# RMS statistics by split float32r matmuls, and a reordered per-layer-embedding tail

A Trainium2 kernel in Tile, reviewed for correctness before it was run.

## The reference

~~~python
import jax, jax.numpy as jnp
from jax import lax
import numpy as np
D_MODEL = 1024
BATCH = 1
SEQ = 512
DEPTH = 1
D_RNN = D_MODEL
RNN_BLOCKS = 16
RNN_BLOCK_W = D_RNN // RNN_BLOCKS
CONV_W = 4
LRU_C = 8.0
HEAD_DIM = 64
N_Q_HEADS = D_MODEL // HEAD_DIM
N_KV_HEADS = 4
GQA_GROUP = N_Q_HEADS // N_KV_HEADS
WINDOW = 128
ATTN_BLOCK = WINDOW
ROPE_THETA = 10000.0
Q_W = N_Q_HEADS * HEAD_DIM
KV_W = N_KV_HEADS * HEAD_DIM
D_FF = 4 * D_MODEL
PLE_DIM = 256
NORM_EPS = 1e-6
IN_WIDTHS = [D_RNN, D_RNN, Q_W, KV_W, KV_W, D_MODEL, D_MODEL]
IN_TOTAL = int(sum(IN_WIDTHS))
SPLIT_IDX = [int(v) for v in np.cumsum(IN_WIDTHS)[:-1]]
kernel_name = 'hybrid_rglru_swa_sink_gated_block'
def _rmsnorm(t, g):
    tf = t.astype(jnp.float32)
    y = tf * lax.rsqrt(jnp.mean(tf * tf, axis=-1, keepdims=True) + NORM_EPS)
    return (y * g.astype(jnp.float32)).astype(t.dtype)
def _rope_tables(S):
    inv = ROPE_THETA ** (-jnp.arange(0, HEAD_DIM, 2, dtype=jnp.float32) / HEAD_DIM)
    ang = jnp.arange(S, dtype=jnp.float32)[:, None] * inv[None, :]
    return jnp.cos(ang), jnp.sin(ang)
def _rope(t, cos, sin):
    tf = t.astype(jnp.float32)
    t1, t2 = jnp.split(tf, 2, axis=-1)
    c = cos[None, :, None, :]
    s = sin[None, :, None, :]
    return jnp.concatenate([t1 * c - t2 * s, t2 * c + t1 * s], axis=-1).astype(t.dtype)
def _causal_conv(t, w, b):
    S = t.shape[1]
    tp = jnp.pad(t, ((0, 0), (CONV_W - 1, 0), (0, 0)))
    out = b + tp[:, 0:S] * w[0]
    for j in range(1, CONV_W):
        out = out + tp[:, j:j + S] * w[j]
    return out
def _rg_lru(xc, w_rg, b_rg, w_ig, b_ig, lam):
    B, S, _ = xc.shape
    xb = xc.reshape(B, S, RNN_BLOCKS, RNN_BLOCK_W)
    r = jax.nn.sigmoid(jnp.einsum('bshi,hij->bshj', xb, w_rg).reshape(B, S, D_RNN) + b_rg)
    i = jax.nn.sigmoid(jnp.einsum('bshi,hij->bshj', xb, w_ig).reshape(B, S, D_RNN) + b_ig)
    log_a = -LRU_C * r.astype(jnp.float32) * jax.nn.softplus(-lam.astype(jnp.float32))
    a = jnp.exp(log_a)
    mult = jnp.sqrt(-jnp.expm1(2.0 * log_a))
    bterm = mult * (i * xc).astype(jnp.float32)
    def combine(left, right):
        a1, b1 = left
        a2, b2 = right
        return a1 * a2, a2 * b1 + b2
    _, h = lax.associative_scan(combine, (a, bterm), axis=1)
    return h.astype(xc.dtype)
def _sliding_window_attention(q, k, v, q_gain, k_gain, sinks, cos, sin):
    B, S, _ = q.shape
    NB = S // ATTN_BLOCK
    q = _rope(_rmsnorm(q.reshape(B, S, N_Q_HEADS, HEAD_DIM), q_gain), cos, sin)
    k = _rope(_rmsnorm(k.reshape(B, S, N_KV_HEADS, HEAD_DIM), k_gain), cos, sin)
    v = v.reshape(B, S, N_KV_HEADS, HEAD_DIM)
    qb = q.reshape(B, NB, ATTN_BLOCK, N_KV_HEADS, GQA_GROUP, HEAD_DIM)
    def band(t):
        tb = t.reshape(B, NB, ATTN_BLOCK, N_KV_HEADS, HEAD_DIM)
        prev = jnp.pad(tb[:, :-1], ((0, 0), (1, 0), (0, 0), (0, 0), (0, 0)))
        return jnp.concatenate([prev, tb], axis=2)
    kb = band(k)
    vb = band(v)
    s = jnp.einsum('bnqkgd,bnckd->bnkgqc', qb, kb).astype(jnp.float32) * (HEAD_DIM ** -0.5)
    qi = jnp.arange(ATTN_BLOCK)[:, None]
    ci = jnp.arange(2 * ATTN_BLOCK)[None, :]
    diff = ATTN_BLOCK + qi - ci
    blk = jnp.arange(NB)[:, None, None]
    valid = (diff >= 0) & (diff < WINDOW) & ((blk - 1) * ATTN_BLOCK + ci >= 0)
    s = jnp.where(valid[None, :, None, None, :, :], s, -jnp.inf)
    sink = sinks.astype(jnp.float32).reshape(N_KV_HEADS, GQA_GROUP)[None, None, :, :, None, None]
    m = jnp.maximum(jnp.max(s, axis=-1, keepdims=True), sink)
    e = jnp.exp(s - m)
    probs = e / (jnp.sum(e, axis=-1, keepdims=True) + jnp.exp(sink - m))
    o = jnp.einsum('bnkgqc,bnckd->bnqkgd', probs.astype(v.dtype), vb)
    return o.reshape(B, S, Q_W)
def setup_inputs(seed: int = 0) -> dict:
    key = jax.random.key(seed)
    ks = jax.random.split(key, 24)
    f32 = jnp.float32
    L = DEPTH
    def nrm(k, shape, scale):
        return jax.random.normal(k, shape, f32) * scale
    u = jax.random.uniform(ks[10], (L, D_RNN), f32, minval=0.9, maxval=0.999)
    s_a = u ** (1.0 / LRU_C)
    lru_lambda = jnp.log(s_a) - jnp.log1p(-s_a)
    return {
        'x': nrm(ks[0], (BATCH, SEQ, D_MODEL), 1.0),
        'p': nrm(ks[1], (DEPTH, BATCH, SEQ, PLE_DIM), 1.0),
        'g_mix': 1.0 + nrm(ks[2], (L, D_MODEL), 0.02),
        'w_in': nrm(ks[3], (L, D_MODEL, IN_TOTAL), D_MODEL ** -0.5),
        'conv_w': nrm(ks[4], (L, CONV_W, D_RNN), CONV_W ** -0.5),
        'conv_b': nrm(ks[5], (L, D_RNN), 0.01),
        'w_rg': nrm(ks[6], (L, RNN_BLOCKS, RNN_BLOCK_W, RNN_BLOCK_W), RNN_BLOCK_W ** -0.5),
        'b_rg': nrm(ks[7], (L, D_RNN), 0.01),
        'w_ig': nrm(ks[8], (L, RNN_BLOCKS, RNN_BLOCK_W, RNN_BLOCK_W), RNN_BLOCK_W ** -0.5),
        'b_ig': nrm(ks[9], (L, D_RNN), 0.01),
        'lru_lambda': lru_lambda,
        'w_rnn_proj': nrm(ks[11], (L, D_RNN, D_MODEL), D_RNN ** -0.5),
        'q_gain': 1.0 + nrm(ks[12], (L, HEAD_DIM), 0.02),
        'k_gain': 1.0 + nrm(ks[13], (L, HEAD_DIM), 0.02),
        'sinks': nrm(ks[14], (L, N_Q_HEADS), 0.5),
        'w_attn_proj': nrm(ks[15], (L, Q_W, D_MODEL), Q_W ** -0.5),
        'w_out': nrm(ks[16], (L, D_MODEL, D_MODEL), D_MODEL ** -0.5),
        'g_mlp': 1.0 + nrm(ks[17], (L, D_MODEL), 0.02),
        'w_up': nrm(ks[18], (L, D_MODEL, D_FF), D_MODEL ** -0.5),
        'w_down': nrm(ks[19], (L, D_FF, D_MODEL), D_FF ** -0.5),
        'g_ple': 1.0 + nrm(ks[20], (L, D_MODEL), 0.02),
        'w_ple_gate': nrm(ks[21], (L, D_MODEL, D_MODEL), D_MODEL ** -0.5),
        'w_ple_proj': nrm(ks[22], (L, PLE_DIM, D_MODEL), PLE_DIM ** -0.5),
    }
def reference(x, p, g_mix, w_in, conv_w, conv_b, w_rg, b_rg, w_ig, b_ig, lru_lambda,
              w_rnn_proj, q_gain, k_gain, sinks, w_attn_proj, w_out, g_mlp, w_up, w_down,
              g_ple, w_ple_gate, w_ple_proj):
    S = x.shape[1]
    cos, sin = _rope_tables(S)
    for l in range(DEPTH):
        h = _rmsnorm(x, g_mix[l])
        z = h @ w_in[l]
        x_rnn, g_rnn, q, k, v, gate_a, gate_b = jnp.split(z, SPLIT_IDX, axis=-1)
        xc = _causal_conv(x_rnn, conv_w[l], conv_b[l])
        hr = _rg_lru(xc, w_rg[l], b_rg[l], w_ig[l], b_ig[l], lru_lambda[l])
        y_a = (hr * jax.nn.gelu(g_rnn)) @ w_rnn_proj[l]
        y_b = _sliding_window_attention(q, k, v, q_gain[l], k_gain[l], sinks[l], cos, sin) @ w_attn_proj[l]
        merged = jax.nn.sigmoid(gate_a) * y_a + jax.nn.sigmoid(gate_b) * y_b
        x = x + merged @ w_out[l]
        hm = _rmsnorm(x, g_mlp[l])
        x = x + jnp.square(jax.nn.relu(hm @ w_up[l])) @ w_down[l]
        e = p[l] @ w_ple_proj[l]
        x = x + e * jax.nn.sigmoid(_rmsnorm(x, g_ple[l]) @ w_ple_gate[l])
    return x
_drawn_inputs = setup_inputs
def setup_inputs(seed=0):
    import zlib
    import numpy as np
    out = dict(_drawn_inputs(seed))
    spreads = {}
    factors = {'g_mix': 7.687,
     'conv_b': 9.256,
     'b_rg': 57.987,
     'b_ig': 51.896,
     'q_gain': 8.0,
     'k_gain': 8.0,
     'sinks': 64.0,
     'g_mlp': 17.072,
     'g_ple': 200.0,
     'w_ple_gate': 29.144,
     'p': 8.0,
     'w_ple_proj': 8.0}
    for name, (base, spread) in spreads.items():
        noise = np.random.default_rng([zlib.crc32(name.encode()), seed]).standard_normal(out[name].shape)
        drawn = base * np.exp(spread * noise) if base else spread * noise
        out[name] = __import__('jax').numpy.asarray(drawn.astype(out[name].dtype))
    for name, factor in factors.items():
        out[name] = (out[name] * factor).astype(out[name].dtype)
    return out
~~~

## The kernel before

This version passed the check below.

~~~python
from contextlib import ExitStack
from functools import partial
import concourse.bass as bass
import concourse.tile as tile
from concourse import mybir
from concourse.masks import make_identity
from concourse._compat import with_exitstack
F32 = mybir.dt.float32
F32R = mybir.dt.float32r
AF = mybir.ActivationFunctionType
ALU = mybir.AluOpType
AX = mybir.AxisListType
PSUM = bass.MemoryType.PSUM
P = 128
S = 512
D = 1024
KC = D // P
HD = 64
NB = S // P
EPS = 1e-6
NEG = -3.0e38
U_QKV = 0
U_X = 12
U_GATE = 20
U_GB = 21
U_GA = 29
U_ATT = 37
U_G = 45
U_RNN = 53
U_OUT = 61
U_MLP = 69
U_PLE = 133
U_PG = 135
N_UNITS = 143
V_GMIX, V_GMLP, V_GPLE, V_CB, V_BRG, V_BIG, V_LAM, V_CW = 0, 8, 16, 24, 32, 40, 48, 56
N_VEC = 56 + 4 * 8
AHEAD = 3
F_BUFS = 24
W_BUFS = 4
N_WARM = 18
CUT = 6
LAG = 2
def weight_order():
    def run(u, n=KC):
        return list(range(u, u + n))
    o = run(U_QKV, 12) + run(U_GB) + run(U_GA)
    for m in range(KC + LAG):
        if m < KC:
            o.append(U_X + m)
        if m >= LAG:
            o.append(U_ATT + m - LAG)
    o += run(U_G) + run(U_RNN) + run(U_OUT) + run(U_MLP, 64) + run(U_PLE, 2) + run(U_PG)
    assert sorted(o + run(U_GATE, 1)) == list(range(N_UNITS))
    return o
@with_exitstack
def layer_kernel(ctx, tc, w_all, x_t, p_t, vecs, row, ctab, out_t):
    nc = tc.nc
    const = ctx.enter_context(tc.tile_pool(name="const", bufs=1))
    wp = ctx.enter_context(tc.tile_pool(name="wp", bufs=2))
    act = ctx.enter_context(tc.tile_pool(name="act", bufs=1))
    ps = ctx.enter_context(tc.tile_pool(name="ps", bufs=1, space=PSUM))
    E = mybir.EngineType
    ctx.enter_context(tc.manual_schedule(engines={E.PE, E.Activation, E.SP, E.Pool}))
    def rtile(name):
        return act.tile([P, 4, 2, S], F32R, tag="r", name=name, bufs=4)
    def rtiles(name):
        return [rtile(f"{name}{i}") for i in range(2)]
    def chunk(tiles, k):
        return tiles[k // 4][:, k % 4]
    def ftile(name):
        return act.tile([P, S], F32, tag="f", name=name, bufs=F_BUFS)
    def mm_ps(name):
        return ps.tile([P, S], F32, tag="mm", name=name, bufs=4)
    def tr_ps(name):
        return ps.tile([P, S], F32, tag="tr", name=name, bufs=2)
    order = weight_order()
    ready = {}
    def wissue(parts=1):
        u = order.pop(0)
        ready[u] = wsplit(u, wp, W_BUFS, parts)
    def wsplit(u, pool, bufs, parts=1):
        raw = wp.tile([P, 1024], F32, tag="wr", name=f"wr{u}", bufs=2)
        wh = pool.tile([P, 1024], F32R, tag="wh", name=f"wh{u}", bufs=bufs)
        wl = pool.tile([P, 1024], F32R, tag="wl", name=f"wl{u}", bufs=bufs)
        n = 1024 // parts
        cuts = [slice(i * n, (i + 1) * n) for i in range(parts)]
        for c in cuts:
            nc.sync.dma_start(raw[:, c], w_all[u][:, c])
        for c in cuts:
            nc.scalar.activation(wh[:, c], raw[:, c], AF.Copy)
            nc.vector.tensor_tensor(out=wl[:, c], in0=raw[:, c], in1=wh[:, c].bitcast(F32),
                                    op=ALU.subtract)
        return wh, wl
    def wload(u):
        while u not in ready or (order and len(ready) <= AHEAD):
            wissue()
        return ready.pop(u)
    def split(src, r):
        nc.scalar.activation(r[:, 0, :], src, AF.Copy)
        nc.vector.tensor_tensor(
            out=r[:, 1, :], in0=src, in1=r[:, 0, :].bitcast(F32), op=ALU.subtract
        )
    def split_scaled(src, scale, r):
        nc.scalar.activation(r[:, 0, :], src, AF.Copy, scale=scale)
        nc.vector.scalar_tensor_tensor(
            out=r[:, 1, :], in0=src, scalar=scale, in1=r[:, 0, :].bitcast(F32),
            op0=ALU.mult, op1=ALU.subtract,
        )
    def mm3(out, ah, al, bh, bl, start, stop):
        nc.tensor.matmul(out, ah, bh, start=start, stop=False)
        nc.tensor.matmul(out, ah, bl, start=False, stop=False)
        nc.tensor.matmul(out, al, bh, start=False, stop=stop)
    def proj(out, w, acts, ks=range(KC), kcs=KC, w0=0, t=slice(0, S)):
        wh, wl = w
        for k in ks:
            c = slice(w0 + k * P, w0 + (k + 1) * P)
            a = chunk(acts, k)
            mm3(out, wh[:, c], wl[:, c], a[:, 0, t], a[:, 1, t], k == 0, k == kcs - 1)
    vec = const.tile([P, N_VEC], F32, name="vec")
    nc.scalar.dma_start(vec, vecs)
    tab = const.tile([P, 768], F32, name="tab")
    rowb = const.tile([P, 144], F32, name="rowb")
    sinkb, qg, kg = rowb[:, 0:16], rowb[:, 16:80], rowb[:, 80:144]
    cosv = tab[:, 0:128].rearrange("p (n d) -> p n d", d=32)
    sinv = tab[:, 128:256].rearrange("p (n d) -> p n d", d=32)
    neg, after = tab[:, 256:384], tab[:, 384:512]
    keep = tab[:, 512:640], tab[:, 640:768]
    ident = const.tile([P, P], F32, name="ident")
    make_identity(nc, ident)
    ones = const.tile([P, P], F32, name="ones")
    nc.gpsimd.memset(ones, 1.0)
    mhalf = const.tile([P, 16], F32, name="mhalf")
    nc.gpsimd.memset(mhalf, -0.5)
    def col(v, m):
        return vec[:, v + m : v + m + 1]
    def rms_bcast(sqacc, name):
        pb = tr_ps(f"pb_{name}")
        nc.tensor.matmul(pb, ones, sqacc, start=True, stop=True)
        ms = ftile(f"ms_{name}")
        nc.vector.tensor_scalar(out=ms, in0=pb, scalar1=1.0 / D, scalar2=EPS,
                                op0=ALU.mult, op1=ALU.add)
        y = act.tile([P, S], F32, tag="rb", name=f"rb_{name}", bufs=1)
        nc.scalar.activation(y, ms, AF.Abs_reciprocal_sqrt)
        t = ftile(f"nt_{name}")
        nc.vector.tensor_tensor(out=t, in0=y, in1=y, op=ALU.mult)
        nc.vector.tensor_tensor(out=t, in0=t, in1=ms, op=ALU.mult)
        nc.vector.tensor_scalar(out=t, in0=t, scalar1=-0.5, scalar2=1.5,
                                op0=ALU.mult, op1=ALU.add)
        nc.vector.tensor_tensor(out=y, in0=y, in1=t, op=ALU.mult)
        return y
    def warm_up():
        pw = tr_ps("pw")
        for _ in range(N_WARM):
            nc.tensor.matmul(pw[:, 0:P], ident, ident, start=True, stop=True)
    def sq_accumulate(src, acc, first, name):
        t = acc if first else ftile(f"sq_{name}")
        nc.scalar.activation(t, src, AF.Square)
        if not first:
            nc.gpsimd.tensor_tensor(out=acc, in0=acc, in1=t, op=ALU.add)
    xg = rtiles("xg")
    sqx = ftile("sqx")
    warm_up()
    xs = []
    for k in range(KC):
        xs.append(ftile(f"x{k}"))
        nc.sync.dma_start(xs[k], x_t[k * P : (k + 1) * P, :])
        split_scaled(xs[k], col(V_GMIX, k), chunk(xg, k))
        if k % 2 == 0 and k < 6:
            wissue(2 if k == 0 else 1)
    for k in range(KC):
        sq_accumulate(xs[k], sqx, k == 0, f"x{k}")
    nc.sync.dma_start(rowb, row.broadcast_to([P, 144]))
    nc.sync.dma_start(tab, ctab)
    att_scope = ExitStack()
    att = att_scope.enter_context(tc.tile_pool(name="att", bufs=1))
    kt = [att.tile([P, 4, S], F32R, name=f"kt{i}") for i in range(2)]
    vt = att.tile([P, NB, 256], F32, name="vt")
    def qkv_group(grp, name, after=()):
        banks = [mm_ps(f"{name}{n}") for n in range(NB)]
        for kp in range(4):
            wh, wl = wload(U_QKV + grp * 4 + kp)
            for kk in range(2):
                k = 2 * kp + kk
                c = slice(kk * S, (kk + 1) * S)
                a = chunk(xg, k)
                for n in range(NB):
                    t = slice(n * P, (n + 1) * P)
                    mm3(banks[n], a[:, 0, t], a[:, 1, t], wh[:, c], wl[:, c],
                        k == 0, k == KC - 1)
            if kp < len(after):
                after[kp]()
        return banks
    msx = const.tile([P, NB], F32, name="msx")
    rtok = const.tile([P, NB], F32, name="rtok")
    e64 = const.tile([P, NB], F32, name="e64")
    def token_stats():
        ptk = tr_ps("ptk")
        for n in range(NB):
            nc.tensor.matmul(ptk[:, 2 * n : 2 * n + 2], sqx[:, n * P : (n + 1) * P],
                             ones[:, 0:2], start=True, stop=True)
        nc.vector.tensor_scalar(
            out=msx, in0=ptk[:, 0 : 2 * NB].rearrange("p (n t) -> p n t", t=2)[:, :, 0],
            scalar1=1.0 / D, scalar2=EPS, op0=ALU.mult, op1=ALU.add)
        nc.vector.tensor_scalar(out=e64, in0=msx, scalar1=HD * EPS, scalar2=None, op0=ALU.mult)
        nc.gpsimd.tensor_tensor(out=rtok, in0=msx, in1=mhalf[:, 0:NB], op=ALU.pow)
    def rope_tables(gain, mul, name):
        cc = const.tile([P, NB, HD], F32, name=f"cc_{name}")
        ss = const.tile([P, NB, HD], F32, name=f"ss_{name}")
        g1 = gain[:, 0:32].unsqueeze(1).broadcast_to([P, NB, 32])
        g2 = gain[:, 32:64].unsqueeze(1).broadcast_to([P, NB, 32])
        tt = nc.gpsimd.tensor_tensor
        tt(out=cc[:, :, 0:32], in0=cosv, in1=g1, op=ALU.mult)
        tt(out=cc[:, :, 32:64], in0=cosv, in1=g2, op=ALU.mult)
        tt(out=ss[:, :, 0:32], in0=sinv, in1=g2, op=ALU.mult)
        tt(out=ss[:, :, 32:64], in0=sinv, in1=g1, op=ALU.mult)
        ts = nc.gpsimd.tensor_scalar
        ts(out=ss[:, :, 0:32], in0=ss[:, :, 0:32], scalar1=-mul, scalar2=1.0,
           op0=ALU.mult, op1=ALU.mult)
        if mul != 1.0:
            ts(out=ss[:, :, 32:64], in0=ss[:, :, 32:64], scalar1=mul, scalar2=1.0,
               op0=ALU.mult, op1=ALU.mult)
            ts(out=cc, in0=cc, scalar1=mul, scalar2=1.0, op0=ALU.mult, op1=ALU.mult)
        return cc, ss
    def big(name):
        return att.tile([P, 4, 256], F32, tag="sm", name=name, bufs=2)
    def k_side(banks):
        kraw = big("kraw")
        for n in range(NB):
            nc.scalar.activation(kraw[:, n, :], banks[n][:, 0:256], AF.Copy)
            nc.vector.tensor_copy(vt[:, n, :], banks[n][:, 256:512])
        return kraw
    def k_scale(kraw):
        kn = big("kn")
        nc.scalar.activation(kn, kraw, AF.Square)
        sc = att.tile([P, NB, 4], F32, name="sck")
        nc.vector.tensor_reduce(out=sc, in_=kn.rearrange("p n (h d) -> p n h d", d=HD),
                                axis=AX.X, op=ALU.add)
        nc.vector.tensor_tensor(out=sc, in0=sc, in1=e64.unsqueeze(2).broadcast_to([P, NB, 4]),
                                op=ALU.add)
        nc.gpsimd.tensor_tensor(out=sc, in0=sc,
                                in1=mhalf.rearrange("p (n h) -> p n h", h=4), op=ALU.pow)
        for n in range(NB):
            nc.gpsimd.tensor_scalar(out=vt[:, n, :], in0=vt[:, n, :],
                                    scalar1=rtok[:, n : n + 1], scalar2=1.0,
                                    op0=ALU.mult, op1=ALU.mult)
        return kn, sc
    def k_rope(kraw, kn, sc):
        def heads(t):
            return t.rearrange("p n (h d) -> p n h d", d=HD)
        def bc(t, lo, hi):
            return t[:, :, lo:hi].unsqueeze(2).broadcast_to([P, NB, 4, hi - lo])
        tt = nc.vector.tensor_tensor
        tt(out=heads(kn), in0=heads(kraw), in1=sc.unsqueeze(3).broadcast_to([P, NB, 4, HD]),
           op=ALU.mult)
        tt(out=heads(kraw), in0=heads(kn), in1=bc(cck, 0, HD), op=ALU.mult)
        for lo, hi in ((0, 32), (32, 64)):
            b = ftile(f"kb{lo}").rearrange("p (n h d) -> p n h d", h=4, d=32)
            src = heads(kn)[:, :, :, 32 - lo : 64 - lo]
            dst = heads(kraw)[:, :, :, lo:hi]
            tt(out=b, in0=src, in1=bc(ssk, lo, hi), op=ALU.mult)
            tt(out=dst, in0=dst, in1=b, op=ALU.add)
    k2s = {}
    def k_split(kraw, n):
        k2 = att.tile([P, 2, 4, 2, HD], F32R, tag="qs", name=f"k2_{n}", bufs=2)
        krb = kraw[:, n, :].rearrange("p (h d) -> p h d", d=HD).unsqueeze(2).broadcast_to(
            [P, 4, 2, HD])
        nc.scalar.activation(k2[:, 0], krb, AF.Copy)
        nc.vector.tensor_tensor(out=k2[:, 1], in0=krb, in1=k2[:, 0].bitcast(F32),
                                op=ALU.subtract)
        k2s[n] = k2
    def k_transpose(n):
        k2 = k2s.pop(n)
        for i in range(2):
            pt = tr_ps(f"pkt{n}_{i}")
            for h in range(4):
                nc.tensor.transpose(
                    pt[:, h * P : (h + 1) * P],
                    k2[:, i, h].bitcast(F32).rearrange("p a d -> p (a d)"), ident)
            nc.vector.tensor_copy(kt[i][:, :, n * P : (n + 1) * P],
                                  pt.rearrange("p (h t) -> p h t", t=P))
    q_raw, q_sc, q_rot, q_t = {}, {}, {}, {}
    def q_evac(j, banks):
        for n in range(NB):
            raw = ftile(f"q{j}{n}")
            if n % 2 == 0:
                nc.scalar.activation(raw, banks[n], AF.Copy)
            else:
                nc.vector.tensor_copy(raw, banks[n])
            q_raw[4 * j + n] = raw
    def q_scale(u):
        n = u % NB
        sq = ftile(f"asq_{u}")
        nc.scalar.activation(sq, q_raw[u], AF.Square)
        sc = att.tile([P, 8], F32, tag="sc", name=f"sc_{u}", bufs=4)
        nc.vector.tensor_reduce(out=sc, in_=sq.rearrange("p (h d) -> p h d", d=HD),
                                axis=AX.X, op=ALU.add)
        nc.vector.tensor_scalar(out=sc, in0=sc, scalar1=e64[:, n : n + 1],
                                scalar2=None, op0=ALU.add)
        nc.gpsimd.tensor_tensor(out=sc, in0=sc, in1=mhalf[:, 0:8], op=ALU.pow)
        q_sc[u] = sc
    def q_rope(u):
        n = u % NB
        src = q_raw.pop(u).rearrange("p (h d) -> p h d", d=HD)
        a = ftile(f"ra_{u}").rearrange("p (h d) -> p h d", d=HD)
        b = ftile(f"rb_{u}").rearrange("p (h d) -> p h d", d=HD)
        tt = nc.vector.tensor_tensor
        def tb(t, lo, hi):
            return t[:, n, lo:hi].unsqueeze(1).broadcast_to([P, 8, hi - lo])
        tt(out=a, in0=src, in1=tb(ccq, 0, HD), op=ALU.mult)
        tt(out=b[:, :, 0:32], in0=src[:, :, 32:64], in1=tb(ssq, 0, 32), op=ALU.mult)
        tt(out=b[:, :, 32:64], in0=src[:, :, 0:32], in1=tb(ssq, 32, 64), op=ALU.mult)
        tt(out=a, in0=a, in1=b, op=ALU.add)
        q2 = att.tile([P, 8, 2, HD], F32R, tag="qs", name=f"q2_{u}", bufs=2)
        nc.scalar.activation(q2[:, :, 0, :], a, AF.Copy)
        q_rot[u] = a, q2
    def q_low(u):
        a, q2 = q_rot[u]
        nc.vector.tensor_tensor(out=q2[:, :, 1, :], in0=a, in1=q2[:, :, 0, :].bitcast(F32),
                                op=ALU.subtract)
    def q_transpose(u):
        _, q2 = q_rot.pop(u)
        for g in range(2):
            pt = tr_ps(f"pqt{u}{g}")
            for i in range(4):
                nc.tensor.transpose(
                    pt[:, i * P : (i + 1) * P],
                    q2[:, 4 * g + i].bitcast(F32).rearrange("p a d -> p (a d)"), ident)
            qt = att.tile([P, 4, P], F32R, tag="qt", name=f"qt{u}{g}", bufs=4)
            nc.scalar.activation(qt, pt.rearrange("p (h t) -> p h t", t=P), AF.Copy)
            q_t[u, g] = qt
    def window(u):
        n = u % NB
        return max(n - 1, 0), (2 if n else 1)
    probs, p_t_ = {}, {}
    def scores(u, g):
        kv = 2 * (u // NB) + g
        b0, nb = window(u)
        pss = ps.tile([P, 4, 256], F32, tag="S", name=f"S{u}{g}", bufs=1)
        for i in range(4):
            for part in range(2):
                nc.tensor.matmul(pss[:, i, :], q_t[u, g][:, i, :],
                                 kt[part][:, kv, b0 * P : b0 * P + 256],
                                 start=part == 0, stop=part == 1)
        return pss
    def heads4(m):
        return m.unsqueeze(1).broadcast_to([P, 4, P])
    def softmax_max(u, g, pss):
        kv = 2 * (u // NB) + g
        sm = big(f"sm{u}{g}").rearrange("p a b -> p (a b)")[:, 0 : 4 * P]
        sm = sm.rearrange("p (i c) -> p i c", c=P)
        if u % NB:
            nc.scalar.activation(sm, pss[:, :, P : 2 * P], AF.Copy)
            nc.vector.copy_predicated(sm, heads4(after.bitcast(mybir.dt.int32)), pss[:, :, 0:P])
        else:
            nc.vector.tensor_tensor(out=sm, in0=pss[:, :, 0:P], in1=heads4(neg), op=ALU.add)
        st = att.tile([P, 4, 4], F32, tag="st", name=f"st{u}{g}", bufs=4)
        m, ngm = st[:, 0], st[:, 1]
        scg = q_sc[u][:, 4 * g : 4 * g + 4]
        sk = sinkb[:, 4 * kv : 4 * kv + 4]
        nc.vector.tensor_reduce(out=m, in_=sm, axis=AX.X, op=ALU.max)
        nc.vector.tensor_tensor(out=m, in0=m, in1=scg, op=ALU.mult)
        nc.vector.tensor_tensor(out=m, in0=m, in1=sk, op=ALU.max)
        nc.vector.tensor_scalar(out=ngm, in0=m, scalar1=-1.0, scalar2=None, op0=ALU.mult)
        nc.vector.tensor_tensor(out=st[:, 3], in0=sk, in1=m, op=ALU.subtract)
        probs[u, g] = sm, st
    def softmax_exp(u, g):
        sm, st = probs[u, g]
        for i in range(4):
            nc.scalar.activation(sm[:, i, :], sm[:, i, :], AF.Exp, bias=st[:, 1, i : i + 1],
                                 scale=q_sc[u][:, 4 * g + i : 4 * g + i + 1],
                                 accum_out=st[:, 2, i : i + 1])
        nc.scalar.activation(st[:, 3], st[:, 3], AF.Exp)
    def softmax_norm(u, g):
        sm, st = probs[u, g]
        den = st[:, 2]
        nc.vector.tensor_tensor(out=den, in0=den, in1=st[:, 3], op=ALU.add)
        nc.vector.reciprocal(den, den)
        for i in range(4):
            nc.gpsimd.tensor_scalar(out=sm[:, i, :], in0=sm[:, i, :],
                                    scalar1=den[:, i : i + 1], scalar2=1.0,
                                    op0=ALU.mult, op1=ALU.mult)
    def p_transpose(u, g):
        sm, _ = probs[u, g]
        pt = tr_ps(f"ppt{u}{g}")
        for i in range(4):
            nc.tensor.transpose(pt[:, i * P : (i + 1) * P], sm[:, i, :], ident)
        p_t_[u, g] = pt
    def p_evac(u, g):
        pt = p_t_.pop((u, g))
        n = window(u)[1]
        for kb in range(n):
            prt = ftile(f"pt{u}{g}{kb}")
            if n == 1:
                nc.scalar.activation(prt, pt, AF.Copy)
            else:
                nc.vector.tensor_tensor(out=prt.rearrange("p (i t) -> p i t", t=P),
                                        in0=pt.rearrange("p (i t) -> p i t", t=P),
                                        in1=heads4(keep[kb]), op=ALU.mult)
            p_t_[u, g, kb] = prt
    def pv(u):
        po = mm_ps(f"po{u}")
        b0, nb = window(u)
        for kb in range(nb):
            for g in range(2):
                kv = 2 * (u // NB) + g
                nc.tensor.matmul(po[g * HD : (g + 1) * HD, :],
                                 vt[:, b0 + kb, kv * HD : (kv + 1) * HD],
                                 p_t_.pop((u, g, kb)), start=kb == 0, stop=kb == nb - 1)
        return po.rearrange("p (i t) -> p i t", t=P)
    def o_split(u, po):
        t = slice(u % NB * P, (u % NB + 1) * P)
        oj = o[u // NB]
        nc.scalar.activation(oj[:, :, 0, t], po, AF.Copy)
        nc.vector.tensor_tensor(out=oj[:, :, 1, t], in0=po, in1=oj[:, :, 0, t].bitcast(F32),
                                op=ALU.subtract)
    kv_banks = qkv_group(0, "pkv")
    kraw = k_side(kv_banks)
    ccq, ssq = rope_tables(qg, 1.0, "q")
    cck, ssk = rope_tables(kg, 8.0, "k")
    norm = {}
    def first_stats():
        token_stats()
        norm["k"] = k_scale(kraw)
        norm["x"] = rms_bcast(sqx, "x")
    lam = vec[:, V_LAM : V_LAM + 8]
    sp = const.tile([P, 8, 6], F32, name="sp")
    e_, s_, s2, pl, rl, c4 = (sp[:, :, i] for i in range(6))
    nc.scalar.activation(e_, lam, AF.Abs)
    nc.scalar.activation(e_, e_, AF.Exp, scale=-1.0)
    nc.vector.tensor_scalar(out=s_, in0=e_, scalar1=2.0, scalar2=None, op0=ALU.add)
    nc.vector.reciprocal(s_, s_)
    nc.vector.tensor_tensor(out=s_, in0=s_, in1=e_, op=ALU.mult)
    nc.vector.tensor_tensor(out=s2, in0=s_, in1=s_, op=ALU.mult)
    nc.vector.tensor_scalar(out=pl, in0=s2, scalar1=1.0 / 17, scalar2=None, op0=ALU.mult)
    for d in (15, 13, 11, 9, 7, 5, 3):
        nc.vector.scalar_tensor_tensor(out=pl, in0=pl, scalar=1.0 / d, in1=s2,
                                       op0=ALU.add, op1=ALU.mult)
    nc.vector.scalar_tensor_tensor(out=pl, in0=pl, scalar=1.0, in1=s_,
                                   op0=ALU.add, op1=ALU.mult)
    nc.vector.tensor_scalar(out=rl, in0=lam, scalar1=-1.0, scalar2=0.0,
                            op0=ALU.mult, op1=ALU.max)
    nc.vector.tensor_scalar(out=rl, in0=rl, scalar1=4.0, scalar2=None, op0=ALU.mult)
    cs = const.tile([P, 2, 8], F32, name="cs")
    nc.vector.scalar_tensor_tensor(out=cs[:, 0, :], in0=pl, scalar=8.0, in1=rl,
                                   op0=ALU.mult, op1=ALU.add)
    nc.vector.tensor_scalar(out=cs[:, 1, :], in0=cs[:, 0, :], scalar1=-2.0, scalar2=None,
                            op0=ALU.mult)
    q_banks = qkv_group(1, "pq0", [
        first_stats,
        lambda: k_rope(kraw, *norm["k"]),
        lambda: (k_split(kraw, 0), k_split(kraw, 1)),
    ])
    q_evac(0, q_banks)
    def q_first():
        q_scale(0)
        q_rope(0)
        q_low(0)
        q_scale(1)
    q_banks = qkv_group(2, "pq1", [
        lambda: (k_transpose(0), k_transpose(1), k_split(kraw, 2)),
        lambda: (k_transpose(2), k_split(kraw, 3), q_first()),
        lambda: k_transpose(3),
    ])
    q_transpose(0)
    rb = norm["x"]
    q_evac(1, q_banks)
    o = [rtile("o0"), rtile("o1")]
    gates = []
    def gate_evac(pg, name):
        gt = ftile(name)
        nc.vector.tensor_tensor(out=gt, in0=pg, in1=rb, op=ALU.mult)
        gates.append(gt)
    fills = [U_GB + m for m in range(KC)] + [U_GA + m for m in range(KC)]
    for u in range(8):
        s0 = scores(u, 0)
        softmax_max(u, 0, s0)
        w0 = wload(fills[len(gates)])
        p0 = mm_ps(f"pgate_{u}_0")
        proj(p0, w0, xg)
        if u:
            p_transpose(u - 1, 1)
            p_evac(u - 1, 1)
        softmax_exp(u, 0)
        if u < 7:
            q_rope(u + 1)
        softmax_norm(u, 0)
        if u < 7:
            q_low(u + 1)
        if u < 6:
            q_scale(u + 2)
        gate_evac(p0, f"gate_{u}_0")
        s1 = scores(u, 1)
        if u:
            o_split(u - 1, pv(u - 1))
        softmax_max(u, 1, s1)
        w1 = wload(fills[len(gates)])
        p1 = mm_ps(f"pgate_{u}_1")
        proj(p1, w1, xg, range(0, CUT))
        if u < 7:
            q_transpose(u + 1)
        softmax_exp(u, 1)
        softmax_norm(u, 1)
        proj(p1, w1, xg, range(CUT, KC))
        gate_evac(p1, f"gate_{u}_1")
        p_transpose(u, 0)
        p_evac(u, 0)
    gb, ga = gates[:KC], gates[KC:]
    rnn = None
    hr = [None] * KC
    conv, gw, batch = {}, [], []
    def x_scale(m, px):
        xb = ftile(f"xb{m}")
        nc.vector.tensor_tensor(out=xb, in0=px, in1=rb, op=ALU.mult)
        xc = rnn.tile([P, S], F32, tag="h", name=f"xc{m}", bufs=KC)
        nc.scalar.activation(xc, xb, AF.Identity, bias=col(V_CB, m), scale=col(V_CW + 24, m))
        conv[m] = xb, xc
    def x_conv(m):
        xb, xc = conv[m]
        for j in range(3):
            sft = 3 - j
            nc.vector.scalar_tensor_tensor(
                out=xc[:, sft:], in0=xb[:, : S - sft], scalar=col(V_CW + 8 * j, m),
                in1=xc[:, sft:], op0=ALU.mult, op1=ALU.add)
        xr = rnn.tile([P, 2, S], F32R, tag="xr", name=f"xr{m}", bufs=3)
        split(xc, xr)
        conv[m] = xc, xr
    def gate_unit(m):
        xc, xr = conv.pop(m)
        halves = [slice(0, HD), slice(HD, P)]
        pgs = [tr_ps(f"pg{m}_{j}") for j in range(2)]
        c = slice(m * P, (m + 1) * P)
        for i, (w, part) in enumerate(((0, 0), (0, 1), (1, 0))):
            for pg, rows in zip(pgs, halves):
                nc.tensor.matmul(pg, gw[w][rows, c], xr[rows, part, :],
                                 start=i == 0, stop=i == 2)
        r = ftile(f"r{m}")
        ig = rnn.tile([P, S], F32, tag="ig", name=f"ig{m}", bufs=4)
        for j, pg in enumerate(pgs):
            own, other = halves[j], halves[1 - j]
            nc.scalar.activation(r[own], pg[own], AF.Sigmoid, bias=col(V_BRG, m)[own])
            nc.scalar.activation(ig[own], pg[other], AF.Sigmoid, bias=col(V_BIG, m)[other])
        return m, xc, (r, ig)
    def gate_post(m, xc, both):
        r, ig = both
        nc.gpsimd.tensor_tensor(out=ig, in0=ig, in1=xc, op=ALU.mult)
        nc.scalar.activation(xc, r, AF.Tanh, scale=cs[:, 0, m : m + 1])
        batch.append((m, r, ig, xc))
    def decay_exp(pair):
        for m, r, ig, t in pair:
            nc.scalar.activation(r, r, AF.Exp, scale=cs[:, 1, m : m + 1])
    def decay(pair):
        for m, r, ig, t in pair:
            nc.vector.scalar_tensor_tensor(out=r, in0=r, scalar=1.0, in1=t,
                                           op0=ALU.add, op1=ALU.mult)
            nc.vector.tensor_scalar(out=r, in0=r, scalar1=-1.0, scalar2=1.0,
                                    op0=ALU.mult, op1=ALU.add)
        for m, r, ig, t in pair:
            nc.scalar.activation(t, t, AF.Sqrt)
    def scan(m, r, ig, t):
        nc.vector.scalar_tensor_tensor(out=t, in0=r, scalar=1.0, in1=t,
                                       op0=ALU.add, op1=ALU.mult)
        nc.vector.tensor_tensor(out=ig, in0=t, in1=ig, op=ALU.mult)
        nc.vector.tensor_tensor_scan(t, r, ig, 0.0, ALU.mult, ALU.add)
        hr[m] = t
    rnn_scope = ExitStack()
    later = [[], []]
    def att_evac(m, py):
        nc.vector.tensor_tensor(out=gb[m], in0=py, in1=gb[m], op=ALU.mult)
    py_last = None
    for m in range(KC + LAG):
        if m < KC:
            w = wload(U_X + m)
            px = mm_ps(f"px{m}")
            proj(px, w, xg, range(0, 4))
            if m == 0:
                p_transpose(7, 1)
                p_evac(7, 1)
            proj(px, w, xg, range(4, 8))
            if m == 0:
                po = pv(7)
                o_split(7, po)
                att_scope.close()
                rnn = rnn_scope.enter_context(tc.tile_pool(name="rnn", bufs=1))
                gw += wsplit(U_GATE, rnn, 1)
        if py_last:
            att_evac(*py_last)
        for f in later.pop(0):
            f()
        later.append([])
        if m < KC:
            x_scale(m, px)
        if LAG <= m < KC + LAG - 1:
            g = gate_unit(m - LAG)
        if m < KC:
            x_conv(m)
        for gt in gb[m : m + 1] or ga[4 * (m - KC) : 4 * (m - KC) + 4]:
            nc.scalar.activation(gt, gt, AF.Sigmoid)
        if m >= LAG:
            w = wload(U_ATT + m - LAG)
            py_last = m - LAG, mm_ps(f"pyb{m - LAG}")
            if m < KC + LAG - 1:
                gate_post(*g)
            proj(py_last[1], w, o)
            if m == KC + LAG - 1:
                gate_post(*gate_unit(m - LAG))
        if len(batch) == 2:
            pair = list(batch)
            batch.clear()
            decay_exp(pair)
            later[0].append(partial(decay, pair))
            later[1] += [partial(scan, *p) for p in pair]
    att_evac(*py_last)
    ys = rtiles("y")
    for m in range(KC):
        w = wload(U_G + m)
        pg = mm_ps(f"pgl{m}")
        proj(pg, w, xg)
        for f in later.pop(0) if later else ():
            f()
        gl = ftile(f"gl{m}")
        nc.vector.tensor_tensor(out=gl, in0=pg, in1=rb, op=ALU.mult)
        nc.scalar.activation(gl, gl, AF.Gelu_apprx_tanh)
        nc.vector.tensor_tensor(out=gl, in0=gl, in1=hr[m], op=ALU.mult)
        split(gl, chunk(ys, m))
    rnn_scope.close()
    ple = ctx.enter_context(tc.tile_pool(name="ple", bufs=1))
    mg = rtiles("mg")
    first = [(wload(U_RNN + m), mm_ps(f"pya{m}")) for m in range(2)]
    for w, py in first:
        proj(py, w, ys, range(0, KC - 1))
    for m in range(KC):
        w, py = first[m] if m < 2 else (wload(U_RNN + m), mm_ps(f"pya{m}"))
        proj(py, w, ys, range(KC - 1 if m < 2 else 0, KC))
        nc.vector.tensor_tensor(out=ga[m], in0=py, in1=ga[m], op=ALU.mult)
        nc.vector.tensor_tensor(out=ga[m], in0=ga[m], in1=gb[m], op=ALU.add)
        split(ga[m], chunk(mg, m))
    def reload(m):
        xk = ftile(f"xr{m}")
        nc.sync.dma_start(xk, x_t[m * P : (m + 1) * P, :])
        return xk
    x1, x1g = [reload(0)], rtiles("x1g")
    sq1 = ftile("sq1")
    for m in range(KC):
        w = wload(U_OUT + m)
        if m + 1 < KC:
            x1.append(reload(m + 1))
        po = mm_ps(f"pout{m}")
        proj(po, w, mg)
        nc.vector.tensor_tensor(out=x1[m], in0=po, in1=x1[m], op=ALU.add)
        split_scaled(x1[m], col(V_GMLP, m), chunk(x1g, m))
        sq_accumulate(x1[m], sq1, m == 0, f"x1_{m}")
    pr = ple.tile([P, 2, 2, S], F32R, name="pr")
    for k in range(2):
        pk = ftile(f"pk{k}")
        nc.sync.dma_start(pk, p_t[k * P : (k + 1) * P, :])
        split(pk, pr[:, k])
    sq2 = ftile("sq2")
    x2g = None
    for grp in range(4):
        us = rtiles(f"u{grp}_")
        for m in range(KC):
            w = wload(U_MLP + 16 * grp + m)
            pu = mm_ps(f"pu{grp}_{m}")
            proj(pu, w, x1g)
            if grp == 0 and m == 0:
                r1 = rms_bcast(sq1, "x1")
            y = ftile(f"up{grp}_{m}")
            nc.vector.tensor_tensor(out=y, in0=pu, in1=r1, op=ALU.mult)
            nc.vector.scalar_tensor_tensor(out=y, in0=y, scalar=0.0, in1=y,
                                           op0=ALU.max, op1=ALU.mult)
            split(y, chunk(us, m))
        if grp == 3:
            x2g = rtiles("x2g")
        for m in range(KC):
            w = wload(U_MLP + 16 * grp + 8 + m)
            pd = mm_ps(f"pd{grp}_{m}")
            proj(pd, w, us)
            nc.vector.tensor_tensor(out=x1[m], in0=pd, in1=x1[m], op=ALU.add)
            if grp == 3:
                split_scaled(x1[m], col(V_GPLE, m), chunk(x2g, m))
                sq_accumulate(x1[m], sq2, m == 0, f"x2_{m}")
    es = []
    for m in range(KC):
        if m % 4 == 0:
            w = wload(U_PLE + m // 4)
        pe = mm_ps(f"pe{m}")
        proj(pe, w, [pr], range(2), 2, (m % 4) * 256)
        e = ftile(f"e{m}")
        nc.scalar.activation(e, pe, AF.Copy)
        es.append(e)
    stores = []
    def store():
        m, t, y = stores.pop(0)
        nc.sync.dma_start(out_t[m * P : (m + 1) * P, t], y)
    for m in range(KC):
        w = wload(U_PG + m)
        parts = 2 if m == KC - 1 else 1
        for i in range(parts):
            pg = mm_ps(f"ppg{m}_{i}")
            t = slice(i * S // parts, (i + 1) * S // parts)
            proj(pg[:, t], w, x2g, t=t)
            if m == 0:
                r2 = rms_bcast(sq2, "x2")
            y = ftile(f"pgt{m}_{i}")[:, t]
            nc.vector.tensor_tensor(out=y, in0=pg[:, t], in1=r2[:, t], op=ALU.mult)
            nc.scalar.activation(y, y, AF.Sigmoid)
            nc.vector.tensor_tensor(out=y, in0=y, in1=es[m][:, t], op=ALU.mult)
            nc.vector.tensor_tensor(out=y, in0=y, in1=x1[m][:, t], op=ALU.add)
            stores.append((m, t, y))
        while len(stores) > (1 if order else 0):
            store()
def _units(w):
    import numpy as np
    n = w.shape[1] // P
    return np.ascontiguousarray(
        w.reshape(KC, P, n, P).transpose(2, 1, 0, 3)).reshape(n, P, KC * P)
def _pack(i):
    import numpy as np
    w_in = i["w_in"][0]
    xr, gr, q, k, v, ga, gb = np.split(w_in, [1024, 2048, 3072, 3328, 3584, 4608], axis=1)
    units = []
    for w in (np.concatenate([k, v], axis=1), q[:, :512], q[:, 512:]):
        units.append(w.reshape(4, 2, P, 512).transpose(0, 2, 1, 3).reshape(4, P, 1024))
    units.append(_units(xr))
    gate = np.zeros((P, KC, 2, 64), np.float32)
    for gi, w in enumerate((i["w_rg"][0], i["w_ig"][0])):
        for b in range(16):
            m, j = b // 2, b % 2
            gate[64 * j : 64 * j + 64, m, (gi + j) % 2, :] = w[b]
    units.append(gate.reshape(1, P, 1024))
    heads = [8 * j + 4 * g + c for j in range(2) for c in range(4) for g in range(2)]
    wa = i["w_attn_proj"][0].reshape(16, 64, 1024)[heads].reshape(1024, 1024)
    units += [_units(gb), _units(ga), _units(wa), _units(gr), _units(i["w_rnn_proj"][0]),
              _units(i["w_out"][0])]
    up, down = i["w_up"][0], i["w_down"][0]
    for g in range(4):
        units.append(_units(up[:, g * 1024 : (g + 1) * 1024]))
        units.append(_units(down[g * 1024 : (g + 1) * 1024]))
    units.append(i["w_ple_proj"][0].reshape(2, P, 2, 4, P).transpose(2, 1, 3, 0, 4)
                 .reshape(2, P, 1024))
    units.append(_units(i["w_ple_gate"][0]))
    w_all = np.concatenate(units, axis=0)
    assert w_all.shape == (N_UNITS, P, 1024)
    b_ig = i["b_ig"][0].reshape(8, 2, 64)[:, ::-1]
    vs = [i["g_mix"][0], i["g_mlp"][0], i["g_ple"][0], i["conv_b"][0], i["b_rg"][0],
          b_ig, i["lru_lambda"][0], *i["conv_w"][0]]
    vecs = np.concatenate([a.reshape(8, P).T for a in vs], axis=1)
    row = np.concatenate([i["sinks"][0], i["q_gain"][0], i["k_gain"][0]]).reshape(1, 144)
    inv = (10000.0 ** (-np.arange(0, 64, 2) / 64)).astype(np.float32)
    ang = np.arange(S, dtype=np.float32)[:, None] * inv[None, :]
    tabs = [t.reshape(NB, P, 32).transpose(1, 0, 2).reshape(P, 128)
            for t in (np.cos(ang), np.sin(ang))]
    qi, ci = np.arange(P)[:, None], np.arange(P)[None, :]
    own = ci <= qi
    ctab = np.concatenate(tabs + [np.where(own, 0.0, NEG), ~own, ~own.T, own.T],
                          axis=1).astype(np.float32)
    c = np.ascontiguousarray
    return {
        "in_w_all": c(w_all), "in_x_t": c(i["x"][0].T), "in_p_t": c(i["p"][0, 0].T),
        "in_vecs": c(vecs), "in_row": c(row), "in_ctab": c(ctab),
    }
def kernel(**inputs):
    import numpy as np
    import concourse.bacc as bacc
    from concourse.bass_utils import run_bass_kernel_spmd
    arrays = _pack({k: np.asarray(v) for k, v in inputs.items()})
    nc = bacc.Bacc("TRN2", target_bir_lowering=False, num_devices=1)
    args = [nc.dram_tensor(n, a.shape, mybir.dt.from_np(a.dtype), kind="ExternalInput").ap()
            for n, a in arrays.items()]
    out = nc.dram_tensor("out_0", (D, S), F32, kind="ExternalOutput").ap()
    with tile.TileContext(nc) as tc:
        layer_kernel(tc, *args, out)
    r = run_bass_kernel_spmd(nc, [arrays], core_ids=[0])
    return np.ascontiguousarray(r.results[0]["out_0"].T).reshape(1, S, D)
~~~

## The change

The broadcast sum of squares in `rms_bcast` moves from a plain fp32 matmul to two float32r matmuls. They use a rounded ones matrix and a high/low split of the accumulator, and the split is prepared ahead of the point of use. The last stage is rearranged: the first embedding unit feeds four kept tiles, then all eight gate projections run, and the second embedding unit comes last. The final work after the last matmul is then only a multiply, an add and a store, with no sigmoid left in that tail.

~~~diff
--- before.py
+++ after.py
@@ -48,9 +48,9 @@
         if m < KC:
             o.append(U_X + m)
         if m >= LAG:
             o.append(U_ATT + m - LAG)
-    o += run(U_G) + run(U_RNN) + run(U_OUT) + run(U_MLP, 64) + run(U_PLE, 2) + run(U_PG)
+    o += run(U_G) + run(U_RNN) + run(U_OUT) + run(U_MLP, 64) + run(U_PLE, 1) + run(U_PG) + run(U_PLE + 1, 1)
     assert sorted(o + run(U_GATE, 1)) == list(range(N_UNITS))
     return o
 @with_exitstack
 def layer_kernel(ctx, tc, w_all, x_t, p_t, vecs, row, ctab, out_t):
@@ -128,15 +128,22 @@
     ident = const.tile([P, P], F32, name="ident")
     make_identity(nc, ident)
     ones = const.tile([P, P], F32, name="ones")
     nc.gpsimd.memset(ones, 1.0)
+    ones_r = const.tile([P, P], F32R, name="ones_r")
+    nc.gpsimd.tensor_copy(ones_r, ones)
     mhalf = const.tile([P, 16], F32, name="mhalf")
     nc.gpsimd.memset(mhalf, -0.5)
     def col(v, m):
         return vec[:, v + m : v + m + 1]
-    def rms_bcast(sqacc, name):
+    def sq_split(sqacc, name):
+        sqs = act.tile([P, 2, S], F32R, tag="sqs", name=f"sqs_{name}", bufs=1)
+        split(sqacc, sqs)
+        return sqs
+    def rms_bcast(sqs, name):
         pb = tr_ps(f"pb_{name}")
-        nc.tensor.matmul(pb, ones, sqacc, start=True, stop=True)
+        for part in range(2):
+            nc.tensor.matmul(pb, ones_r, sqs[:, part, :], start=part == 0, stop=part == 1)
         ms = ftile(f"ms_{name}")
         nc.vector.tensor_scalar(out=ms, in0=pb, scalar1=1.0 / D, scalar2=EPS,
                                 op0=ALU.mult, op1=ALU.add)
         y = act.tile([P, S], F32, tag="rb", name=f"rb_{name}", bufs=1)
@@ -417,12 +424,13 @@
     kraw = k_side(kv_banks)
     ccq, ssq = rope_tables(qg, 1.0, "q")
     cck, ssk = rope_tables(kg, 8.0, "k")
     norm = {}
+    sqs_x = sq_split(sqx, "x")
     def first_stats():
         token_stats()
         norm["k"] = k_scale(kraw)
-        norm["x"] = rms_bcast(sqx, "x")
+        norm["x"] = rms_bcast(sqs_x, "x")
     lam = vec[:, V_LAM : V_LAM + 8]
     sp = const.tile([P, 8, 6], F32, name="sp")
     e_, s_, s2, pl, rl, c4 = (sp[:, :, i] for i in range(6))
     nc.scalar.activation(e_, lam, AF.Abs)
@@ -648,8 +656,9 @@
         proj(po, w, mg)
         nc.vector.tensor_tensor(out=x1[m], in0=po, in1=x1[m], op=ALU.add)
         split_scaled(x1[m], col(V_GMLP, m), chunk(x1g, m))
         sq_accumulate(x1[m], sq1, m == 0, f"x1_{m}")
+    sqs_1 = sq_split(sq1, "x1")
     pr = ple.tile([P, 2, 2, S], F32R, name="pr")
     for k in range(2):
         pk = ftile(f"pk{k}")
         nc.sync.dma_start(pk, p_t[k * P : (k + 1) * P, :])
@@ -662,9 +671,9 @@
             w = wload(U_MLP + 16 * grp + m)
             pu = mm_ps(f"pu{grp}_{m}")
             proj(pu, w, x1g)
             if grp == 0 and m == 0:
-                r1 = rms_bcast(sq1, "x1")
+                r1 = rms_bcast(sqs_1, "x1")
             y = ftile(f"up{grp}_{m}")
             nc.vector.tensor_tensor(out=y, in0=pu, in1=r1, op=ALU.mult)
             nc.vector.scalar_tensor_tensor(out=y, in0=y, scalar=0.0, in1=y,
                                            op0=ALU.max, op1=ALU.mult)
@@ -678,37 +687,49 @@
             nc.vector.tensor_tensor(out=x1[m], in0=pd, in1=x1[m], op=ALU.add)
             if grp == 3:
                 split_scaled(x1[m], col(V_GPLE, m), chunk(x2g, m))
                 sq_accumulate(x1[m], sq2, m == 0, f"x2_{m}")
-    es = []
-    for m in range(KC):
-        if m % 4 == 0:
-            w = wload(U_PLE + m // 4)
-        pe = mm_ps(f"pe{m}")
-        proj(pe, w, [pr], range(2), 2, (m % 4) * 256)
-        e = ftile(f"e{m}")
-        nc.scalar.activation(e, pe, AF.Copy)
-        es.append(e)
+    sqs_2 = sq_split(sq2, "x2")
     stores = []
     def store():
         m, t, y = stores.pop(0)
         nc.sync.dma_start(out_t[m * P : (m + 1) * P, t], y)
+    def embed(m, w, t):
+        pe = mm_ps(f"pe{m}_{t.start}")
+        proj(pe[:, t], w, [pr], range(2), 2, (m % 4) * 256, t=t)
+        return pe
+    def finish(m, e, y, t):
+        nc.vector.tensor_tensor(out=y[:, t], in0=e[:, t], in1=y[:, t], op=ALU.mult)
+        nc.vector.tensor_tensor(out=y[:, t], in0=y[:, t], in1=x1[m][:, t], op=ALU.add)
+        stores.append((m, t, y[:, t]))
+    full = slice(0, S)
+    es = []
+    w = wload(U_PLE)
+    for m in range(4):
+        es.append(ftile(f"e{m}"))
+        nc.scalar.activation(es[m], embed(m, w, full), AF.Copy)
+    ys = []
     for m in range(KC):
         w = wload(U_PG + m)
+        pg = mm_ps(f"ppg{m}")
+        proj(pg, w, x2g)
+        if m == 0:
+            r2 = rms_bcast(sqs_2, "x2")
+        y = ftile(f"pgt{m}")
+        nc.vector.tensor_tensor(out=y, in0=pg, in1=r2, op=ALU.mult)
+        nc.scalar.activation(y, y, AF.Sigmoid)
+        ys.append(y)
+        if m < 4:
+            finish(m, es[m], y, full)
+        if len(stores) > 1:
+            store()
+    w = wload(U_PLE + 1)
+    for m in range(4, KC):
         parts = 2 if m == KC - 1 else 1
         for i in range(parts):
-            pg = mm_ps(f"ppg{m}_{i}")
             t = slice(i * S // parts, (i + 1) * S // parts)
-            proj(pg[:, t], w, x2g, t=t)
-            if m == 0:
-                r2 = rms_bcast(sq2, "x2")
-            y = ftile(f"pgt{m}_{i}")[:, t]
-            nc.vector.tensor_tensor(out=y, in0=pg[:, t], in1=r2[:, t], op=ALU.mult)
-            nc.scalar.activation(y, y, AF.Sigmoid)
-            nc.vector.tensor_tensor(out=y, in0=y, in1=es[m][:, t], op=ALU.mult)
-            nc.vector.tensor_tensor(out=y, in0=y, in1=x1[m][:, t], op=ALU.add)
-            stores.append((m, t, y))
-        while len(stores) > (1 if order else 0):
+            finish(m, embed(m, w, t), ys[m], t)
+        while stores:
             store()
 def _units(w):
     import numpy as np
     n = w.shape[1] // P
~~~

## The check

The check is the build for the chip, then a run in the instruction-level simulator with its race detector on. The run must end, and the outputs must be finite and agree with the reference within bounds. The ways it can end:

A. it passes
B. a data race: two accesses to the same memory (SBUF, PSUM or DRAM) that nothing orders, a PSUM bank conflict among them
C. a semaphore race: a wait that different increments can meet, or an increment or clear that is not ordered with a wait and can change what the wait sees
D. deadlock or hang: instructions wait on each other for ever, whether the build finds the cycle, the simulator stops, or the run times out
E. NaN or inf turns up in an output or on the way
F. wrong values: finite, but they differ from the reference by more than the check allows
G. a read of memory that was never written or still holds another tile's data, or an access out of bounds
H. the build refuses the kernel: no space, an operand or instruction that the hardware rules do not allow, or a check of the builder such as low-precision accumulation
I. the chip stops the program with an error

## The review, before the run

**SBUF space (greatest risk).** The change adds two tiles that take new space. `ones_r` is 128×4 = 512 B per partition in `const`. Tag `sqs` in `act`, `[P, 2, S]` F32R with one buffer, is 4096 B. Both pools stay open for the whole kernel, so the total at the peak is what counts. Bytes per partition:

- `const`, old tiles: vec 352, tab 3072, rowb 576, ident and ones 1024, mhalf 64, three small tiles padded to 96, four rope tables 4096, sp 192, cs 64. Sum 9536.
- `wp`: wr 2×4096, wh 4×4096, wl 4×4096. Sum 40960.
- `act`, old tiles: r 4×16384, f 24×2048, rb 2048. Sum 116736.
- `att`: kt 16384, vt 4096, sm 8192, sck 64, qs 8192, sc 128, qt 8192, st 256. Sum 45504.

The old peak is 212736 B. The Trainium skill's SBUF page gives 224 KiB active per partition, with 16 KiB reserved for DMA descriptors. About 208 KiB = 212992 B is left, so the old version fitted with 256 B to spare.

The new peak is 212736 + 4608 = 217344 B, which is 4352 B over.

The `rnn` phase has h 16384, xr 12288, ig 8192 and wh/wl 8192, sum 45056. It was 212288 B and becomes 216896 B, also over. Both phases sat just under the same line, which suggests the buffer counts were fitted to it.

Nothing is given back: `F_BUFS = 24`, `W_BUFS = 4` and the `r` tag's `bufs=4` are unchanged. `sqs_x` is written and read while `att` is open, so it cannot use space freed later.

The one escape is an allocator that does not reserve the 16 KiB. In that case 217344 fits in 229376.

**PSUM.** `mm` 4 banks, `tr` 2 and `S` 2 make 8, unchanged. `embed` uses `mm_ps`, and each tile is drained by ACT (m < 4) or by `finish`. Safe.

**Slots of tag f in the tail.** Eight `x1`, four `es`, eight `ys`, and `ms` and `nt` make 22 of 24. `sq2` is free once `sq_split` has read it. No cycle.

**Weights.** The order `run(U_PLE, 1) + run(U_PG) + run(U_PLE + 1, 1)` matches the three load sites and still satisfies the sorted assert. `AHEAD = 3` plus the unit in use fills the four `wh` slots, as before. The second unit is read with `(m % 4) * 256` for m = 4..7, which matches the packing.

**Reuse of `sqs`.** The three users are far apart, and Tile orders each write after the earlier matmuls. `sqx` also stays live for `token_stats`, which still reads the fp32 tile.

**Engine order.** `sq_split` waits on Pool's accumulation, which is issued earlier. `ones_r` is copied on Pool right after the memset. No engine waits on a later instruction of its own queue.

**Stores.** The gate loop leaves one entry pending, and `while stores` flushes it along with the rest. The last row block is stored as two disjoint halves. Each DMA reads its slice after `finish`.

**Accumulation flags.** `start=part == 0, stop=part == 1` over one bank forms one group. For m = 7 the two halves use separate `mm` tiles, and only the written columns are read.

**Numerics.** The ones are exact. The high part plus the residual keeps about the precision the other split products already rely on. Computing `e*y + x1` straight from PSUM changes nothing of note, and `finish` has only one PSUM input.

The place that deserves least trust is the new `tag="sqs"` allocation in `act`, with `ones_r` beside it, against the 256 B that were left.

A 17%, B 1%, C 0.5%, D 2%, E 0.5%, F 2%, G 1%, H 75.5%, I 0.5%

Forecast: H.

## The result

The version was refused by the build.

~~~text
ValueError: Not enough space for pool "att" with 44.4375 kb per partition, max_allocated=0 in MemoryType.SB. There was 40.03125 kb per partition left
  Pool allocated at kernel.py:182
  line 793, in kernel: layer_kernel(tc, *args, out)
~~~

## The repair

A later version passed the same check. Against the failing version:

~~~diff
--- before.py
+++ after.py
@@ -127,22 +127,21 @@
     keep = tab[:, 512:640], tab[:, 640:768]
     ident = const.tile([P, P], F32, name="ident")
     make_identity(nc, ident)
-    ones = const.tile([P, P], F32, name="ones")
-    nc.gpsimd.memset(ones, 1.0)
-    ones_r = const.tile([P, P], F32R, name="ones_r")
-    nc.gpsimd.tensor_copy(ones_r, ones)
+    ones = const.tile([P, P], F32R, name="ones")
+    nc.gpsimd.memset(ones.bitcast(F32), 1.0)
     mhalf = const.tile([P, 16], F32, name="mhalf")
     nc.gpsimd.memset(mhalf, -0.5)
     def col(v, m):
         return vec[:, v + m : v + m + 1]
     def sq_split(sqacc, name):
-        sqs = act.tile([P, 2, S], F32R, tag="sqs", name=f"sqs_{name}", bufs=1)
-        split(sqacc, sqs)
+        sqs = [act.tile([P, S], F32R, tag="f", name=f"sq{i}_{name}", bufs=F_BUFS) for i in "hl"]
+        nc.scalar.activation(sqs[0], sqacc, AF.Copy)
+        nc.vector.tensor_tensor(out=sqs[1], in0=sqacc, in1=sqs[0].bitcast(F32), op=ALU.subtract)
         return sqs
     def rms_bcast(sqs, name):
         pb = tr_ps(f"pb_{name}")
         for part in range(2):
-            nc.tensor.matmul(pb, ones_r, sqs[:, part, :], start=part == 0, stop=part == 1)
+            nc.tensor.matmul(pb, ones, sqs[part], start=part == 0, stop=part == 1)
         ms = ftile(f"ms_{name}")
         nc.vector.tensor_scalar(out=ms, in0=pb, scalar1=1.0 / D, scalar2=EPS,
                                 op0=ALU.mult, op1=ALU.add)
@@ -204,7 +203,7 @@
         ptk = tr_ps("ptk")
         for n in range(NB):
             nc.tensor.matmul(ptk[:, 2 * n : 2 * n + 2], sqx[:, n * P : (n + 1) * P],
-                             ones[:, 0:2], start=True, stop=True)
+                             ones[:, 0:2].bitcast(F32), start=True, stop=True)
         nc.vector.tensor_scalar(
             out=msx, in0=ptk[:, 0 : 2 * NB].rearrange("p (n t) -> p n t", t=2)[:, :, 0],
             scalar1=1.0 / D, scalar2=EPS, op0=ALU.mult, op1=ALU.add)
~~~

## Which parts matter

Each of these was run through the same check:

- only the part of the repair at lines 145 to 145 (from `nc.tensor.matmul(pb, ones_r, sqs[:, part, :], start=part == 0, stop=pa`) of the failing version: was refused by the build ("AssertionError: matmul contraction dimension (K) mismatch: lhsT has 128, rhs has 2 /   line 456, in layer_kernel: q_banks = qkv_group(1, "pq0", [ /   line 198, in qkv_group: after[kp]()")
- only the part of the repair at lines 207 to 207 (from `ones[:, 0:2], start=True, stop=True)`) of the failing version: was refused by the build, as before
- the repair without its part at lines 130 to 133 (from `ones = const.tile([P, P], F32, name="ones")`) of the failing version: was refused by the build ("AssertionError: matmul: lhsT has dtype dt.float32 and rhs dt.float32r; when either input is float32 or float32r both must have the same dtype (the compiler back end fails NEFF generation with NCC_IBIR034 "Mixing of 32-bit and non-32-bit Matmult inputs not supported"); tensor_copy one operand into a tile of the other's dtype /   line 457, in layer_kernel: q_banks = qkv_group(1, "pq0", [ /   line 199, in qkv_group: after[kp]()")
- the repair without its part at lines 139 to 140 (from `sqs = act.tile([P, 2, S], F32R, tag="sqs", name=f"sqs_{name}", bufs=1)`) of the failing version: was refused by the build ("AssertionError: matmul contraction dimension (K) mismatch: lhsT has 128, rhs has 2 /   line 454, in layer_kernel: q_banks = qkv_group(1, "pq0", [ /   line 196, in qkv_group: after[kp]()")
- the repair without its part at lines 207 to 207 (from `ones[:, 0:2], start=True, stop=True)`) of the failing version: was refused by the build ("AssertionError: matmul: lhsT has dtype dt.float32 and rhs dt.float32r; when either input is float32 or float32r both must have the same dtype (the compiler back end fails NEFF generation with NCC_IBIR034 "Mixing of 32-bit and non-32-bit Matmult inputs not supported"); tensor_copy one operand into a tile of the other's dtype /   line 455, in layer_kernel: q_banks = qkv_group(1, "pq0", [ /   line 197, in qkv_group: after[kp]()")

## Why

The build ran out of SBUF. Two added allocations cause it:

- `ones_r = const.tile([P, P], F32R, name="ones_r")` takes 128×4 = 512 B per partition.
- `sqs = act.tile([P, 2, S], F32R, tag="sqs", name=f"sqs_{name}", bufs=1)` takes 2×512×4 = 4096 B per partition. Its tag is new, so it gets a slot of its own beside the existing ones.

Together they add 4608 B. `const` and `act` stay open for the whole kernel, so these bytes are missing from the SBUF left for the pools opened later, `att` and `rnn` among them.

The tool's numbers fit this. The pool `att` holds kt 16384, vt 4096, sm 8192, sck 64, qs 8192, sc 128, qt 8192 and st 256. The sum is 45504 B, which is exactly the 44.4375 kb of the message. The space left was 40.03125 kb, or 40992 B, so the shortfall is 4512 B. Without the two additions 45600 B would have been left, and `att` would have fitted with 96 B to spare. That agrees with the version before the change, which built. With a margin of 96 B, either addition alone should overflow; neither was run alone.

The repair gives back both allocations:

- `ones = const.tile([P, P], F32R, name="ones")` with `nc.gpsimd.memset(ones.bitcast(F32), 1.0)` makes one tile serve both uses, so `ones_r` and its copy go. This returns 512 B.
- In `sq_split` the two halves become separate `[P, S]` tiles with `tag="f"` and `bufs=F_BUFS`. They borrow two of the 24 slots that already exist and `sqs` goes. This returns 4096 B.

The footprint is then that of the passing version. This is a cure: the demand itself shrinks, and the repaired version passes the whole check.

The other two parts of the repair save no space and only keep the code consistent. `nc.tensor.matmul(pb, ones, sqs[part], ...)` follows the new tile and the list. `ones[:, 0:2].bitcast(F32)` in `token_stats` keeps both operands of that matmul fp32, because `sqx` is still an fp32 tile.

The part runs confirm this coupling. The bitcast alone left the original refusal in place. The new matmul line alone, and the repair without the `sqs` part, met a contraction mismatch (128 against 2). The repair without the `ones` part, or without the bitcast, met the float32 and float32r mismatch.

These assertions come up while the instructions are being traced, inside `qkv_group`. They replace the space message, so the runs do not show whether one half of the saving would have been enough. That rests on the 96 B alone.

The rest of the change has nothing to do with the refusal. The repair does not touch the weight order, `embed`, `finish` or the split of the embedding stage, and they pass with it.

Two things are not settled. By the tile sizes, `const`, `wp` and `act` hold 171840 B after the change; with the 40992 B left that makes 212832 B, which is 160 B below 208 KiB. Nothing shown says where those 160 B go. The `rnn` pool, at 45056 B by the same count, would not have fitted either, but the message names only `att`.

## On a chip

No program was produced, so nothing could go wrong on a chip; the build's allocator objects. The Trainium skill's page on SBUF gives 224 KiB of active memory per partition with 16 KiB kept for DMA descriptors, and the demand of about 217 thousand bytes is more than the remaining 208 KiB but less than the 224 KiB. What would happen if tiles were placed in the reserved part is shown nowhere.

## The review in hindsight

The review was right in letter and cause. What decided it was summing every tile of every pool open at the same time, before and after, and seeing that 4608 B of new tiles met a margin of a few hundred bytes with "Nothing is given back". Its figure for `att`, 45504, is the tool's 44.4375 kb to the byte.

One small flaw is real. It wrote "About 208 KiB = 212992 B" but then used that figure as exact, and stated that "the old version fitted with 256 B to spare" and that the new one was "4352 B over". The message implies 96 B and 4512 B, so 160 B were unaccounted for. That did not matter against 4608 B, but it would have for an addition between 96 and 256 B. The margins should have been given as approximate too.

It also kept open an escape, an allocator that does not reserve the 16 KiB. The refusal closes that.

## What to carry to other kernels

When a change adds a tile or a new tag to a pool that lives for the whole kernel, sum the bytes per partition of all pools open together, before and after, and compare the addition with the margin. A new tag with one buffer is still a new slot; borrowing slots of an existing tag of the same shape, with its `bufs` unchanged, adds no space, but check that slots come free when they are needed, since a tile without a slot waits and can deadlock the build. A bitcast converts nothing, so check that the same bits give the wanted value in both dtypes, as 1.0 does here, before one tile serves an operand needed in two dtypes of equal width; every matmul that reads it as float32 or float32r must then have both operands in the same dtype.
